# A change to a kernel

A Trainium2 kernel in raw Bass. Each change is traced through the code before it is run; then its result is given, and at the end why.

## The inputs

From the reference program:

~~~python
D_MODEL = 1024
BATCH = 1
SEQ = 512
DEPTH = 2
CHUNK = 64
Q_BLOCK = 128
N_MIXERS = 2
ATTN_HEADS = 8
ATTN_HEAD_DIM = 64
ATTN_WIDTH = ATTN_HEADS * 2 * ATTN_HEAD_DIM
ROPE_DIM = ATTN_HEAD_DIM // 4
ROPE_THETA = 500000.0
CONV_WIDTH = 3
CONV_CH = D_MODEL
D_FF = -(-8 * D_MODEL // (3 * 256)) * 256
ALPHA = (2 * DEPTH) ** 0.25
BETA = (8 * DEPTH) ** -0.25
N_ATTN_LAYERS = (DEPTH + 1) // 2
N_CONV_LAYERS = DEPTH // 2
LN_EPS = 1e-5
NEG_INF = -1e30
DEPTH_2 = 1
N_HEADS_ATTN = 8
N_KV_HEADS = 2
HEAD_DIM_ATTN = 64
ATTN_GROUP = N_HEADS_ATTN // N_KV_HEADS
WINDOW = 128
ATTN_BLOCK = WINDOW
N_REL_BUCKETS = 32
REL_MAX_DISTANCE = 128
N_HEADS_MLSTM = 4
HEAD_DIM_MLSTM = 128
MLSTM_CHUNK = 64
CONV_WIDTH_2 = 5
ATTN_Q_W = N_HEADS_ATTN * HEAD_DIM_ATTN
ATTN_KV_W = N_KV_HEADS * HEAD_DIM_ATTN
MLSTM_W = N_HEADS_MLSTM * HEAD_DIM_MLSTM
MLSTM_GATE_W = 2 * 2 * N_HEADS_MLSTM
MERGE_W = 2 * D_MODEL
D_IN_PROJ = sum(IN_SPLITS)
N_GROUPS = 4
EXPERTS_PER_GROUP = 8
TOP_K_EXPERT = 2
def setup_inputs(seed=0):
    out = dict(first_inputs(seed))
    for name, value in second_inputs(seed + 1).items():
        if name != "x":
            out[name + "_2"] = value
    return out
def setup_inputs(seed=0):
    import zlib
    import numpy as np
    out = dict(_drawn_inputs(seed))
    spreads = {}
    factors = {'attn_lambda_q2': 5.712,
     'attn_subln_g': 2.909,
     'norm1_g_2': 3.376,
     'attn_q_gain_2': 6.664,
     'attn_k_gain_2': 7.375,
     'attn_sink_2': 8.0,
     'mlstm_conv_b_2': 18.733,
     'mlstm_out_gain_2': 4.933,
     'merge_b_2': 7.072,
     'norm2_g_2': 2.704,
     'b_router_group_2': 3.343,
     'b_router_expert_2': 3.149}
    for name, (base, spread) in spreads.items():
        noise = np.random.default_rng([zlib.crc32(name.encode()), seed]).standard_normal(out[name].shape)
        drawn = base * np.exp(spread * noise) if base else spread * noise
        out[name] = __import__('jax').numpy.asarray(drawn.astype(out[name].dtype))
    for name, factor in factors.items():
        out[name] = (out[name] * factor).astype(out[name].dtype)
    return out
~~~

## The kernel

This version passes the check below. Parts that the changes do not touch are left out, as marked.

~~~python
import math
from contextlib import ExitStack, contextmanager
import numpy as np
import concourse.bass as bass
from concourse import mybir
F32 = mybir.dt.float32
F32R = mybir.dt.float32r
I32 = mybir.dt.int32
U32 = mybir.dt.uint32
ALU = mybir.AluOpType
ACT = mybir.ActivationFunctionType
AX_X = mybir.AxisListType.X
P = 128
SEQ = 512
TILES = SEQ // P
D = 1024
DC = D // P
BANKF = 512
HEADS = 8
# ... lines 20 to 26 left out
LN_EPS = 1e-5
# ... lines 28 to 56 left out
RING = 4
U1 = TILES * HEADS
# ... lines 59 to 72 left out
class Count:
    def __init__(self, sem):
        self.sem, self.start, self.n, self.first = sem, 0, 0, 0
    def add(self, k=1):
        self.n += k
        return self.now
    @property
    def now(self):
        return self.start + self.n
    def mod(self, m):
        return (self.first + self.n) % m
# ... lines 84 to 103 left out
def build(nc, A, out):
    ctx = ExitStack()
    with ctx:
# ... lines 107 to 113 left out
        def sem(name):
            return ctx.enter_context(nc.semaphore(name))
# ... lines 116 to 118 left out
        xhi = place("xhi", [P, DC, SEQ], F32R)
        xlo = place("xlo", [P, DC, SEQ], F32R)
# ... lines 121 to 126 left out
        ident = place("ident", [P, P], F32)
# ... lines 128 to 131 left out
        nmax = place("nmax", [P, 2, 2], F32)
        lsum = place("lsum", [P, 2, 2], F32)
# ... lines 134 to 137 left out
        vtok = place("vtok", [P, TILES, D], F32, aa)
        qk = place("qk", [P, 2, TILES, BANKF], F32, aa)
        prob = place("prob", [P, 2, 2, SEQ], F32, aa)
# ... lines 141 to 147 left out
        oss = place("oss", [P, U1], F32, aa)
        orstd = place("orstd", [P, U1], F32, aa)
        rl = place("rl", [P, U1, 2], F32, aa)
        ratio = place("ratio", [P, 2], F32, aa)
        gsub = place("gsub", [P, 2], F32, aa)
# ... lines 153 to 160 left out
        wo_hi = [place(f"wo_hi{i}", [P, 2, BANKF], F32R, [wo_at[i]])[:, :, :] for i in range(RING)]
        wo_lo = [place(f"wo_lo{i}", [P, 2, BANKF], F32R, [wo_at[i] + 4096])[:, :, :] for i in range(RING)]
# ... lines 163 to 251 left out
        before = gb[:, 1, 384:512]
# ... lines 253 to 255 left out
        g3 = place("g3", [P, D], F32, [af[0]])
        assert af[0] + 4096 <= nc.sbuf_usable_end and max(ad[0], at2[0], am[0]) <= nc.sbuf_usable_end
        assert max(aa[0], af[0], ac[0]) <= nc.sbuf_usable_end, (aa[0], af[0], nc.sbuf_usable_end)
        relrows = nc.dram_tensor("relrows", [HEADS, P * NREL], F32, kind="Internal").ap()
        y2d = nc.dram_tensor("y2d", [TOP * SEQ, D], F32, kind="Internal").ap()
        x2d = nc.dram_tensor("x2d", [SEQ, D], F32, kind="Internal").ap()
        ps = ctx.enter_context(nc.psum_tensor("ps", [P, 8, BANKF], F32))
# ... lines 263 to 265 left out
        w_used = sem("w_used")
        acc_free = sem("acc_free")
        tile_full = sem("tile_full")
# ... lines 269 to 281 left out
        rope_done = sem("rope_done")
        qk_turned = sem("qk_turned")
        s_full = sem("s_full")
        max_ready = sem("max_ready")
        exp_done = sem("exp_done")
        a_ready = sem("a_ready")
        a_turned = sem("a_turned")
        at_ready = sem("at_ready")
        o_full = sem("o_full")
        o_kept = sem("o_kept")
        o_sq = sem("o_sq")
# ... lines 293 to 298 stand in the diff
        side_ready = sem("side_ready")
        k_hi = sem("k_hi")
        k_lo = sem("k_lo")
        cw_in = sem("cw_in")
        rel_in = sem("rel_in")
        pool_step = sem("pool_step")
# ... lines 305 to 384 left out
        scr4 = scr[:, :, :].rearrange("p a (b n) -> p (a b) n", n=BANKF)
        def sc2(k, w):
            return scr[:, 0, (k % 2) * 512:(k % 2) * 512 + w]
        def pT2(k, w):
            return scr[:, 1, (k % 2) * 512:(k % 2) * 512 + w]
        cut = gb[:, 1, 0:2 * P].rearrange("p (d t) -> p d t", d=2)
        sw = [scr4, sw1[:, :, :]]
        relkept = qkT[:, HEADS:2 * HEADS, :]
# ... lines 393 to 398 stand in the diff
            pair = [0]
            loads = [Count(w_loaded[s]) for s in range(RING)]
            hi, lo = Count(w_hi), Count(w_lo)
            def slot_free(j, since=None):
                if since is None and j < RING:
                    return
                sp.wait_ge(w_hi, j - RING + 1)
                sp.wait_ge(w_lo, j - RING + 1)
            def load(parts):
                j = pair[0]
                slot_free(j)
                for dst, src in parts(j % RING):
                    sp.dma_start(dst, src).then_inc(w_loaded[j % RING], 16)
                pair[0] += 1
            def moe_loads(sp):
                wx = A["l_expert"]
                sp.wait_ge(w_used, pair[0])
# ... lines 416 to 429 left out
                for t in range(TILES):
                    for k in range(TOP):
                        sp.dma_start(wexp[2 * t + k][:, 0:D], y2d[k * SEQ + t * P:k * SEQ + (t + 1) * P, :]).then_inc(y_in[t], 16)
# ... lines 433 to 436 left out
            def rows_stream(w, chunks, tail, halves):
                steps = [(k, half) for k in range(0, chunks - tail, 2) for half in range(2)]
                steps += [(k, half) for half in halves for k in range(chunks - tail, chunks, 2)]
# ... lines 440 to 445 left out
            def looped(n, parts):
                j0 = pair[0]
                with sp.Fori(0, n) as g:
                    for u in range(RING):
# ... lines 450 to 452 left out
                        for dst, src in parts(g, u, s):
                            sp.dma_start(dst, src).then_inc(w_loaded[s], 16)
# ... lines 455 to 494 left out
        def _(act):
            loads = [Count(w_loaded[s]) for s in range(RING)]
            hi, step = Count(w_hi), Count(act_step)
            used = Count(w_used)
            xthi = Count(xt_hi)
            sd = Count(sd_ready)
            def split(cols=BANKF, dmas=1, behind=RING, dst=None):
                s = hi.mod(RING)
                act.wait_ge(w_loaded[s], loads[s].add(16 * dmas))
                if dst is None and hi.first + hi.n >= RING:
                    act.wait_ge(w_used, hi.now - (behind - 1))
                act.copy(whi[:, s, :, 0:cols] if dst is None else dst, wraw[:, s, :, 0:cols]).then_inc(w_hi, 1)
                hi.add()
            def xt_split(t):
                for b in range(2):
                    act.wait_ge(xt_full, xthi.now + 1)
                    act.copy(xhi[:, 4 * b:4 * b + 4, t * P:(t + 1) * P],
                             ps[:, 2 * t + b, :].rearrange("p (c n) -> p c n", c=4)).then_inc(xt_hi, 1)
                    xthi.add()
            def roots(t, kinds):
                for kind in kinds:
                    act.wait_ge(ms_ready, sd.now + 1)
                    act.activation(rstd[:, t:t + 1], mv[:, t, 1:2], ACT.Sqrt, bias=epsc[:, kind:kind + 1],
                                   scale=1.0 if kind == 0 else 1.0 / D).then_inc(sd_ready, 1)
                    sd.add()
            def norm_tail(next_split, kinds=(0,), order=(0, 1, 2, 3), split_tile=xt_split):
                roots(order[0], kinds)
                roots(order[1], kinds)
                split_tile(order[0])
                split_tile(order[1])
                roots(order[2], kinds)
                for _ in range(RING):
                    next_split()
                split_tile(order[2])
                roots(order[3], kinds)
                split_tile(order[3])
            act.dma_start(ident[:, :], A["c_ident"]).then_inc(const_in, 16)
# ... lines 532 to 536 left out
            act.dma_start(gsub[:, 0:1], A["attn_subln_g"][0].rearrange("(e a) -> e a", a=1)).then_inc(const_in, 16)
            act.dma_start(gb[:, 0, :], A["ln1_g"][0].partition_broadcast(P)).then_inc(gb_in, 16)
            act.dma_start(gb[:, 1, :], A["ln1_b"][0].partition_broadcast(P)).then_inc(gb_in, 16)
            act.dma_start(rows[0:BUCKETS + 1, 0, 0:HEADS], A["l_rel_table"]).then_inc(rel_in, 16)
            act.dma_start(rows[0:BUCKETS + 1, 1, :], A["c_buckets"]).then_inc(rel_in, 16)
            for _ in range(RING):
                split()
            for t in range(TILES):
                xt_split(t)
            act.wait_ge(rel_kept, 2)
            act.dma_start(relrows.rearrange("h (q c) -> q h c", c=NREL), relkept).then_inc(rel_stored, 16)
            for g in range(1, 6):
                for _ in range(4):
# ... lines 550 to 571 stand in the diff
                    act.wait_ge(a_turned, u + 1)
                    if u >= 2:
                        act.wait_ge(o_full, u - 1)
                    act.copy(attnT[:, u % 2, 0:nk], ps[:, 4 + u % 2, 0:nk]).then_inc(at_ready, 1)
                if k >= 4:
                    u = k - 4
                    b, h = divmod(u, HEADS)
                    act.wait_ge(o_kept, u + 1)
                    if u:
# ... lines 581 to 595 stand in the diff
            free.add(6)
            def next_norm(g, b):
                act.dma_start(gb[:, 0, :], g.partition_broadcast(P)).then_inc(gb_in, 16)
                if b is not None:
                    act.dma_start(gb[:, 1, :], b.partition_broadcast(P)).then_inc(gb_in, 16)
            def product_groups(n, dmas, cols, take, keep, next_split):
                per = {c: RING for c in (hi, used)} | {c: 1 for c in (free, kh, side)}
                per |= {c: 16 * dmas for c in loads}
                def body(g, following):
                    for _ in range(RING):
                        following()
                    act.wait_ge(w_used, used.add(RING))
                    act.wait_ge(acc_free, free.now)
                    par = free.mod(2)
                    take(par).then_inc(side_ready, 1)
                    side.add()
                    act.wait_ge(acc_free, free.add())
                    keep(g).then_inc(k_hi, 1)
                    kh.add()
                groups(act, n - 1, per, lambda g: body(g, lambda: split(cols=cols, dmas=dmas)))
                body(n - 1, next_split)
            def ffn(next_split, kinds=(0,)):
                product_groups(
                    FC // 2, 2, BANKF,
                    lambda par: act.activation(scr[:, 0, :], ps[:, 4 * par:4 * par + 2, :].rearrange("p b n -> p (b n)"), ACT.Silu),
                    lambda g: act.copy(hhi[:, bass.ds(g * 2, 2), :].rearrange("p c n -> p (c n)"), scr[:, 1, :]),
                    lambda: split())
                first = hi.now - RING
                for _ in range(FC - 3 * RING):
                    split()
                for i in range(RING):
                    act.wait_ge(w_used, first + 2 * (i + 1))
                    split(dst=down_hi[i])
                for _ in range(RING):
                    split(behind=2 * RING)
                used.add(FC)
                norm_tail(next_split, kinds)
            norm_tail(lambda: split(dmas=2, behind=2 * RING))
            next_norm(A["ln2_g"][0], A["ln2_b"][0])
            ffn(lambda: split(cols=3 * P, dmas=3, behind=2 * RING))
# ... lines 636 to 655 left out
            def root2(cols):
                act.wait_ge(n2_ms, n2s.now + 1)
                act.activation(ds2[:, 0:cols], ds2[:, 0:cols], ACT.Sqrt).then_inc(n2_sd, 1)
# ... lines 659 to 667 left out
            for d in range(2):
                f = slice(64 * d + 32, 64 * d + 36)
                act.wait_ge(gate_arg, d + 1)
                act.activation(rows[f, 1, :], rows[f, 1, :], ACT.Exp).then_inc(gate_exp, 1)
            for d in range(2):
                f = slice(64 * d + 32, 64 * d + 36)
                act.wait_ge(gate_exp, d + 1)
                act.activation(rows[f, 2, :], rows[f, 1, :], ACT.Ln, bias=1.0).then_inc(gate_ln, 1)
# ... lines 676 to 679 left out
            def side_kept(g):
                act.wait_ge(w_used, first + 4 * (g + 1))
# ... lines 682 to 688 left out
            def keep_probs(j):
# ... lines 690 to 694 left out
                act.copy(pT2(j, w), ps[:, 2, 0:w]).then_inc(c2_keptT, 1)
            for k in range(U1 + 2):
# ... lines 697 to 700 left out
                if k < U1:
# ... lines 702 to 706 left out
                    act.activation(sc2(k, w), sc2(k, w), ACT.Exp, bias=nmax[:, 0, k % 2:k % 2 + 1],
                                   accum_out=lsum[:, 0, k % 2:k % 2 + 1]).then_inc(c2_exp, 1)
                    act.activation(lsum[:, 1, k % 2:k % 2 + 1], vecs[:, V_SINK + h:V_SINK + h + 1], ACT.Exp,
                                   bias=nmax[:, 0, k % 2:k % 2 + 1]).then_inc(c2_exp, 1)
# ... lines 711 to 714 left out
                if 10 <= k < 14:
                    for n in range(2 * (k - 10), 2 * (k - 10) + 2):
                        act.wait_ge(conv_done, n + 1)
                        act.activation(qkm[:, n, :], qkm[:, n, :], ACT.Silu, bias=vecs[:, V_CONVB + n:V_CONVB + n + 1]).then_inc(conv_silu, 1)
                if k >= 2 and k % HEADS == 1:
                    n = (k - 2) // HEADS
                    act.wait_ge(c2_out, k - 1)
                    act.copy(q2T[:, :, n * P:(n + 1) * P], ps[:, 3, :].rearrange("p (c n) -> p c n", n=P)).then_inc(ya_kept, 1)
            used.add(4 * len(PARTS))
            act.wait_ge(cols_kept, 2)
            act.activation(enm[:, :, :], enm[:, :, :], ACT.Exp).then_inc(enm_ready, 1)
            def weigh(u):
                h, d = divmod(u, 2)
                act.wait_ge(diag_ready, u + 1)
                for si in range(TILES):
# ... lines 730 to 732 left out
                    if t1 > t0:
                        act.activation(wt[:, si, t0:t1], ps[:, 4 + u % 2, t0:t1], ACT.Exp,
                                       bias=acol[:, si, 64 * d + h:64 * d + h + 1]).then_inc(wt_part, 1)
                    dia = slice(si * P, (si + 1) * P)
                    act.activation(wt[:, si, dia], diag[:, u % 2, dia], ACT.Exp,
                                   bias=acol[:, si, 64 * d + h:64 * d + h + 1]).then_inc(wt_ready, 1)
# ... lines 739 to 762 left out
            act.activation(ds2[:, 16:32], ds2[:, 16:32], ACT.Sqrt, bias=epsc[:, 1:2], scale=1.0 / P).then_inc(hm_sd, 1)
            for h in range(MH):
                act.wait_ge(hm_turned, h + 1)
                act.activation(xhi[:, 4 + h, :], ps[:, 4 + h, :], ACT.Identity, scale=vecs[:, V_OG + h:V_OG + h + 1]).then_inc(ym_hi, 1)
            for half in range(2):
# ... lines 768 to 770 left out
                act.copy(uhi[:, 4 * half:4 * half + 4, :], mgs[:, 4 * half:4 * half + 4, :]).then_inc(u_hi, 1)
# ... lines 772 to 782 left out
            act.activation(earg[:, :, :], earg[:, :, :], ACT.Exp).then_inc(e_exp, 1)
            act.wait_ge(routed, 1)
            more = act.value_load(be[0:1, UNITS:UNITS + 1], min_val=EXPERTS // 2 - 1, max_val=PAIRS - 1)
            def keep_tokens(n):
                act.wait_ge(xg_turned, n + 1)
                act.copy(mx[:, :, :].rearrange("p (b c) n -> p b (c n)", b=2), ps[:, 4:6, :]).then_inc(mx_ready, 1)
# ... lines 789 to 800 left out
        def _(pool):
            lo = Count(w_lo)
            def split(cols=BANKF, dst=None):
                s = lo.mod(RING)
                pool.wait_ge(w_hi, lo.now + 1)
                h, l = dst or (whi[:, s, :, 0:cols], wlo[:, s, :, 0:cols])
                pool.tensor_tensor(l, wraw[:, s, :, 0:cols], h.bitcast(F32), ALU.subtract).then_inc(w_lo, 1)
                lo.add()
            def extra_splits(his, los):
                for dst in zip(his, los):
                    split(dst=dst)
            def splits(n, cols=BANKF):
                with turns(pool, n // RING, {lo: RING}):
                    for _ in range(RING):
                        split(cols)
# ... lines 816 to 822 stand in the diff
            splits(DC * 4, 3 * P)
            extra_splits(cout_hi, cout_lo)
            splits(RING)
            splits(FC // 2 * 4 + FC - 2 * RING)
            extra_splits(down_hi, down_lo)
            splits(RING)
# ... lines 829 to 837 left out
            pool.tensor_tensor(gwlo[:, :, :, 0:4], g4, gwhi[:, :, :, 0:4].bitcast(F32), ALU.subtract).then_inc(gw_split, 1)
            splits(4, 2 * KVW)
            splits(4 * 8)
            pool.wait_ge(w_used, lo.now)
            pool.wait_ge(ya_kept, TILES)
            for u in range(2 * MH):
                if u < 4:
                    pool.tensor_copy(xhi[:, u, :], q2T[:, u, :]).then_inc(ya_hi, 1)
                    pool.wait_ge(ya_hi, u + 1)
                    pool.tensor_tensor(xlo[:, u, :], q2T[:, u, :], xhi[:, u, :].bitcast(F32), ALU.subtract).then_inc(ya_lo, 1)
                else:
                    split()
# ... lines 850 to 854 left out
            pool.tensor_tensor(rwlo[:, :, :], rwraw[:, :, :], rwhi[:, :, :].bitcast(F32), ALU.subtract).then_inc(rw_split, 1)
            pool.wait_ge(w_lo, lo.now)
            pool.wait_ge(w_used, lo.now)
# ... lines 858 to 868 left out
            def column(m, n):
                if steps.n or not isinstance(n, int):
                    pool.wait_ge(idx_now, steps.now)
                pool.tensor_copy(nowi[:, m, 0:1], idx[:, m, bass.ds(n, 1)]).then_inc(idx_now, 1)
                pool.wait_ge(idx_now, steps.add())
                pool.tensor_tensor(mark[:, :], ident[:, 0:1], ident[:, 0:1], ALU.mult).then_inc(idx_now, 1)
# ... lines 875 to 894 left out
        def _(dve):
            step = Count(dve_step)
            used, free, tfull = Count(w_used), Count(acc_free), Count(tile_full)
            ms, xn, xtlo = Count(ms_ready), Count(xn_ready), Count(xt_lo)
            gbs = Count(gb_in)
            def run(ins, count=step):
                ins.then_inc(count.sem, 1)
                dve.wait_ge(count.sem, count.add())
            relk = Count(rel_kept)
            def xt_low(t):
                for b in range(2):
                    dve.wait_ge(xt_hi, xtlo.now + 1)
                    hiv, lov = (x[:, 4 * b:4 * b + 4, t * P:(t + 1) * P] for x in (xhi, xlo))
# ... lines 908 to 913 left out
            def ln_rest(t, last=None):
# ... lines 915 to 920 left out
                dve.wait_ge(sd_ready, ms.now)
# ... lines 922 to 925 left out
            def norm_stage(chunks, half, rest, tail=2 * RING, order=(0, 1, 2, 3)):
                end = used.add(chunks)
                for n, t in enumerate(order[:3]):
                    dve.wait_ge(tile_full, tfull.add())
# ... lines 930 to 932 left out
                    if n:
                        xt_low(order[n - 1])
                t = order[3]
                dve.wait_ge(w_used, end - tail // 2)
                half(t, 0)
                xt_low(order[2])
                dve.wait_ge(w_used, end)
# ... lines 940 to 943 left out
            run(dve.memset(epsc[:, 0:1], LN_EPS))
# ... lines 945 to 952 left out
            def rope(g):
                v = qk[:, g % 2, :, :]
                dve.wait_ge(w_used, used.add(DC // 2))
# ... lines 956 to 962 left out
                run(dve.tensor_tensor(x1, r[:, 0, :, :], r[:, 1, :, :], ALU.subtract))
                run(dve.tensor_tensor(x2, r[:, 2, :, :], r[:, 3, :, :], ALU.add), ropes)
            ropes = Count(rope_done)
            def keep_turned(g):
                dve.wait_ge(qk_turned, g + 1)
                run(dve.tensor_scalar(qkT[:, 4 * g:4 * g + 4, :], ps[:, 4 * (g % 2):4 * (g % 2) + 4, :],
                                      DH ** -0.5 if g < 2 else 1.0, None, ALU.mult), free)
            rope(0)
            for g in range(1, 4):
                if g == 3:
                    dve.wait_ge(rel_stored, 16)
# ... lines 974 to 983 stand in the diff
            run(dve.tensor_reduce(lams[:, 0:2], lamv[:, 0::2, :], AX_X, ALU.add), lp)
            dve.wait_ge(lam_exp, 1)
            run(dve.tensor_tensor(lams[:, 4:5], lams[:, 3:4], lams[:, 2:3], ALU.subtract))
            run(dve.tensor_scalar(lams[:, 5:6], lams[:, 4:5], LAM_INIT, None, ALU.subtract))
            run(dve.tensor_scalar(gsub[:, 1:2], gsub[:, 0:1], 1.0 - LAM_INIT, None, ALU.mult))
            mx, ar, ok = Count(max_ready), Count(a_ready), Count(o_kept)
            oms, onr, olr = Count(oms_ready), Count(on_ready), Count(ol_ready)
            def peak(u):
                nk = (u // HEADS + 1) * P
                bk = 2 * (u % 2)
                dve.wait_ge(s_full, u + 1)
                run(dve.memset(ps[0:CHUNK, bk:bk + 2, nk - CHUNK:nk], NEG))
                run(dve.tensor_reduce(nmax[:, u % 2, :], ps[:, bk:bk + 2, 0:nk], AX_X, ALU.max, negate=True), mx)
            def mix(u):
                nk = (u // HEADS + 1) * P
                q = u % 2
                dve.wait_ge(exp_done, 2 * u + 2)
                run(dve.reciprocal(rl[:, u, :], lsum[:, q, :]))
                run(dve.scalar_tensor_tensor(ratio[:, q:q + 1], lsum[:, q, 0:1], lams[:, 5:6], rl[:, u, 1:2], ALU.mult, ALU.mult))
                if u >= 2:
                    dve.wait_ge(a_turned, u - 1)
                run(dve.scalar_tensor_tensor(attn[:, q, 0:nk], prob[:, q, 1, 0:nk], ratio[:, q:q + 1],
                                             prob[:, q, 0, 0:nk], ALU.mult, ALU.add), ar)
            def keep_o(u):
                b, h = divmod(u, HEADS)
                dve.wait_ge(o_full, u + 1)
                run(dve.tensor_scalar(otok[:, b, h * P:(h + 1) * P], ps[:, 6 + u % 2, 0:P], rl[:, u, 0:1], None, ALU.mult), ok)
            peak(0)
            for k in range(U1 + 3):
                if 1 <= k <= U1:
# ... lines 1014 to 1042 stand in the diff
                def body(g):
                    par = free.mod(2)
                    dve.wait_ge(w_used, used.add(RING))
                    dve.wait_ge(side_ready, side.add())
                    run(make(g, par), free)
                    dve.wait_ge(k_hi, kh.add())
                    run(low(g), kl)
                groups(dve, n, {used: RING, side: 1, kh: 1, free: 1, kl: 1} | per_step, body)
            per_step = {}
            def ffn(rest=ln_rest):
                product_groups(
# ... lines 1054 to 1056 left out
                    lambda g: dve.tensor_tensor(hlo[:, bass.ds(g * 2, 2), :].rearrange("p c n -> p (c n)"), scr[:, 1, :],
                                                hhi[:, bass.ds(g * 2, 2), :].rearrange("p c n -> p (c n)").bitcast(F32),
                                                ALU.subtract))
# ... lines 1060 to 1073 left out
            product_groups(
                DC, gated,
                lambda g: dve.tensor_tensor(ylo[:, bass.ds(g, 1), :].rearrange("p c n -> p (c n)"), scr[:, 1, 0:SEQ],
                                            yhi[:, bass.ds(g, 1), :].rearrange("p c n -> p (c n)").bitcast(F32), ALU.subtract))
            gb_due[0] = 32
            norm_stage(DC, ln_half, ln_rest, order=CONV_ORDER)
            per_step = {}
            def rms_scale(t, gain):
                h, x = hres[:, t, :], scr[:, t % 2, :]
                dve.wait_ge(sd_ready, ms.now)
                run(dve.reciprocal(rstd[:, t:t + 1], rstd[:, t:t + 1]))
# ... lines 1085 to 1098 left out
            def head_norm(v, s, n, cols):
# ... lines 1100 to 1102 left out
                dve.wait_ge(n2_sd, n2m.now)
                run(dve.reciprocal(ds2[:, 0:n], ds2[:, 0:n]))
                return ds2[:, 0:n].unsqueeze(2).to_broadcast([P, n, DH2])
            dve.wait_ge(w_used, used.add(4))
# ... lines 1107 to 1111 left out
            dve.wait_ge(w_used, used.add(4))
# ... lines 1113 to 1158 left out
            dve.wait_ge(w_used, used.add(4))
# ... lines 1160 to 1163 left out
            dve.wait_ge(relb_in, 16 * HEADS)
            for k in range(U1):
# ... lines 1166 to 1170 left out
                if ENDED.get(k) == KM:
                    dve.wait_ge(w_used, first + 4)
                    for b in range(MH):
                        run(dve.tensor_copy(cpad[1][:, b, PADT:PADT + SEQ], ps[:, 4 + b, :]), bf)
                if ENDED.get(k) == VM:
                    dve.wait_ge(w_used, first + 8)
# ... lines 1177 to 1257 left out
            for half in range(2):
                ga_, gm_ = mgs[:, 4 * half:4 * half + 4, :], mgs[:, 8 + 4 * half:12 + 4 * half, :]
                for g in (ga_, gm_):
                    par = free.mod(2)
                    dve.wait_ge(w_used, used.add(2))
# ... lines 1263 to 1334 left out
            mine = rs[:, 3:6:2, 0, :]
# ... lines 1336 to 1392 left out
            for t in range(TILES):
                dve.wait_ge(y_in[t], 32)
                for k in range(TOP):
                    run(dve.scalar_tensor_tensor(hres[:, t, :], wexp[2 * t + k][:, 0:D],
                                                 wk[:, k, t:t + 1], hres[:, t, :], ALU.mult, ALU.add), xn if k else step)
        @block.tensor
        def _(pe):
            pair = Count(w_used)
            xt = Count(xt_full)
            free, klo, xlow, xnr = Count(acc_free), Count(k_lo), Count(xt_lo), Count(xn_ready)
            def pair_ready(ahead=0):
                pe.wait_ge(w_lo, pair.now + 1 + ahead)
            def three(dst, ahi, alo, bhi, blo, start, stop):
                pe.matmul(dst, ahi, bhi, start=start, stop=False)
                pe.matmul(dst, ahi, blo, start=False, stop=False)
                return pe.matmul(dst, alo, bhi, start=False, stop=stop)
            def turn(t, src):
                for c in range(DC):
                    mm = pe.transpose(ps[:, 2 * t + c // 4, (c % 4) * P:(c % 4 + 1) * P], src[:, c * P:(c + 1) * P], ident[:, :])
                    if c % 4 == 3:
                        mm.then_inc(xt_full, 1)
                        xt.add()
            def turn_normed(t, source=None):
                src = source(t) if source else hres[:, t, :]
                for b in range(2):
                    pe.wait_ge(xn_ready, xnr.add())
                    for c in range(4 * b, 4 * b + 4):
# ... lines 1420 to 1426 stand in the diff
                    if u == 2:
                        pe.wait_ge(xt_lo, xlow.now)
                    s = pair.mod(RING)
                    for c in range(2):
                        k = 2 * u + c
                        for t in range(TILES):
                            tok = slice(t * P, (t + 1) * P)
                            mm = three(ps[:, 4 * par + t, 0:cols], xhi[:, k, tok], xlo[:, k, tok],
# ... lines 1435 to 1440 stand in the diff
                    pe.wait_ge(acc_free, free.now - 1)
                for u in range(chunks // 2):
                    pair_ready()
                    if u == 2:
                        pe.wait_ge(xt_lo, xlow.now)
                    s = pair.mod(RING)
                    for c in range(2):
                        k = 2 * u + c
                        for b in range(banks):
                            f = slice(b * P, (b + 1) * P)
                            mm = three(ps[:, 4 * par + b, :], whi[:, s, c, f], wlo[:, s, c, f],
                                       xhi[:, first + k, :], xlo[:, first + k, :], k == 0, k == chunks - 1)
                    mm.then_inc(w_used, 1)
                    pair.add()
                    if between and u == 0:
                        between()
                free.add()
            def ffn(source=None, middle=RING):
                groups(pe, FC // 2, {pair: RING, free: 1}, lambda g: feature_group(4))
                base = klo.now
# ... lines 1461 to 1467 stand in the diff
                        tok = slice(t * P, (t + 1) * P)
                        mm = three(ps[:, 2 * t + half, :], ahi[:, k0 + c, tok], alo[:, k0 + c, tok],
                                   bhi[:, c, :], blo[:, c, :], k0 + c == 0, k0 + c == chunks - 1)
                    return mm
                ring = lambda n: (whi[:, (pair.mod(RING) + n) % RING, :, :], wlo[:, (pair.mod(RING) + n) % RING, :, :])
                pe.wait_ge(acc_free, free.now - 1)
                late = (free.first + free.n - 1) % 2
                if chunks > tail:
                    for tiles in ((2 - 2 * late, 3 - 2 * late), (2 * late, 2 * late + 1)):
                        for n in range(2):
                            pair_ready(n)
                            if tiles[0] == 2 * late:
                                pe.wait_ge(acc_free, free.now)
                            for t in tiles:
                                ready(0, t)
                                mm = products(t, n, 0, *ring(n))
                            if tiles[0] == 2 * late:
                                mm.then_inc(w_used, 1)
                    pair.add(2)
                    for k0 in range(2, chunks - tail, 2):
                        for half in range(2):
                            pair_ready()
                            ready(k0, 0)
                            for t in range(TILES):
                                mm = products(t, half, k0, *ring(0))
                            mm.then_inc(w_used, 1)
                            pair.add()
                ks = range(chunks - tail, chunks, 2)
                steps = [(half, k0) for half in halves for k0 in ks]
                kept = list(extra) + [ring(len(extra) + n) for n in range(RING)] if halves[0] == 1 else [ring(n) for n in range(RING)] + list(extra)
                steps = [(n, half, k0, kept[n]) for n, (half, k0) in enumerate(steps)]
                for p, t in enumerate(order):
                    pe.wait_ge(acc_free, free.now - (1 if chunks <= tail and t // 2 != late else 0))
                    mine = steps if p < 3 else sorted(steps, key=lambda a: (a[1], a[0]))
                    for m, (n, half, k0, (bhi, blo)) in enumerate(mine):
                        if p == 0:
                            pair_ready(n)
                        ready(k0, t)
                        mm = products(t, half, k0, bhi, blo)
                        if p == 3:
# ... lines 1508 to 1515 stand in the diff
                turn_normed(order[3], source)
                pe.wait_ge(xt_lo, xlow.add(2 * TILES) - 1)
            pe.wait_ge(rel_in, 32)
            for h in range(HEADS):
                mm = pe.matmul(ps[:, h, :], rows[0:BUCKETS + 1, 0, h:h + 1].to_broadcast([BUCKETS + 1, P]),
                               rows[0:BUCKETS + 1, 1, :], start=True, stop=True)
                if h % 4 == 3:
                    mm.then_inc(rel_full, 1)
            pe.wait_ge(rel_kept, 2)
            pe.wait_ge(const_in, 16 * 8)
            pe.wait_ge(x_in, 16)
# ... lines 1527 to 1546 stand in the diff
                if u >= 2:
                    pe.wait_ge(exp_done, 2 * (u - 1))
                for c in range(2):
                    part = slice(c * DH, (c + 1) * DH)
# ... lines 1551 to 1556 stand in the diff
                    pe.wait_ge(at_ready, u - 1)
                for j in range(u // HEADS + 1):
                    mm = pe.transpose(ps[:, 4 + u % 2, j * P:(j + 1) * P], attn[:, u % 2, j * P:(j + 1) * P], ident[:, :])
                mm.then_inc(a_turned, 1)
            def values(u):
                b, h = divmod(u, HEADS)
                pe.wait_ge(at_ready, u + 1)
                if u >= 2:
                    pe.wait_ge(o_kept, u - 1)
                for j in range(b + 1):
# ... lines 1567 to 1588 stand in the diff
            row_sums(yhi, ylo, DC, list(zip(cout_hi, cout_lo)), order=CONV_ORDER,
                     ready=lambda k, t: pe.wait_ge(k_lo, base + k + 2))
            klo.add(DC)
            normed = lambda t: scr[:, t % 2, :]
            ffn(normed, middle=6)
            def token_cols(cols):
                if free.first + free.n >= 2:
                    pe.wait_ge(acc_free, free.now - 1)
                token_group(cols)
                free.add()
            token_cols(QW)
            token_cols(2 * KVW)
            def part(g, u, c, banks, token=False):
# ... lines 1602 to 1604 left out
                for b in range(4):
# ... lines 1606 to 1610 left out
                    f = slice(b * P, (b + 1) * P)
                    if token:
                        mm = three(ps[:, banks + b, :], xhi[:, k, f], xlo[:, k, f], whi[:, s, c, :], wlo[:, s, c, :], k == 0, k == DC - 1)
                    else:
                        mm = three(ps[:, banks + b, :], whi[:, s, c, f], wlo[:, s, c, f], xhi[:, k, :], xlo[:, k, :], k == 0, k == DC - 1)
                if c == 1:
                    mm.then_inc(w_used, 1)
                    pair.add()
            pe.wait_ge(acc_free, free.now - 1)
# ... lines 1620 to 1622 left out
            pe.wait_ge(acc_free, free.now)
            pe.wait_ge(n2_done, 1)
            for c in range(4):
                for t in range(TILES):
                    mm = pe.transpose(ps[:, 4 + c, t * P:(t + 1) * P], qn[:, t, c * P:(c + 1) * P], ident[:, :])
# ... lines 1628 to 1742 left out
            row_sums(uhi, ulo, DC, [], normed, halves=(0, 1), middle=2,
                     ready=lambda k, t: pe.wait_ge(u_lo, k // 4 + 1))
            pe.wait_ge(xt_lo, xlow.now)
# ... lines 1746 to 1823 left out
    half, exact = BUCKETS // 2, BUCKETS // 4
# ... lines 1825 to 1851 left out
        np.repeat(a.astype(np.float32).reshape(TILES, P, 1, HALF), 8, axis=2).transpose(1, 0, 2, 3))
# ... lines 1853 to 1896 left out
~~~

## The check

Each version is built for the chip and then run in the instruction-level simulator with its race detector on. The run must end, and the outputs must be finite and agree with the reference within bounds. A version can fail by a data race, a semaphore race, a deadlock, NaN or inf, wrong values, a read of memory that it has not written, or a refusal by the build. The simulator fills memory that was never written with NaN and refuses most reads of bytes that still belong to an earlier tile.

## Change 1, to the kernel above

~~~diff
--- before.py
+++ after.py
@@ -293,6 +293,10 @@
         oms_ready = sem("oms_ready")
         osd_ready = sem("osd_ready")
         on_ready = sem("on_ready")
+        on_front = sem("on_front")
+        on_pool = sem("on_pool")
+        v_kept = sem("v_kept")
+        orecip = sem("orecip")
         on_turned = sem("on_turned")
         oh_ready = sem("oh_ready")
         ol_ready = sem("ol_ready")
@@ -393,6 +397,10 @@
         otok = qk[:, :, :, :].rearrange("p a t n -> p (a t n)").rearrange("p (b d) -> p b d", d=D)
         wq = A["attn_w_qkv"][0].rearrange("(k p) n -> p k n", p=P)
         wo = A["attn_w_o"][0].rearrange("(k p) n -> p k n", p=P)
+        def scaled_o(b, h0, h1):
+            o = otok[:, b, h0 * P:h1 * P].rearrange("p (h e) -> p h e", e=P)
+            r = orstd[:, b * HEADS + h0:b * HEADS + h1].unsqueeze(2).to_broadcast([P, h1 - h0, P])
+            return o, o, r
         block = ctx.enter_context(nc.Block())
         @block.sync
         def _(sp):
@@ -550,22 +558,38 @@
                     split()
             act.wait_ge(lam_prod, 1)
             act.activation(lams[:, 2:4], lams[:, 0:2], ACT.Exp).then_inc(lam_exp, 1)
-            for _ in range(RING):
-                split()
-            act.wait_ge(rope_done, 4)
-            split(dst=wo_hi[0])
-            split(dst=wo_hi[1])
+            def exps(u):
+                nk = (u // HEADS + 1) * P
+                act.wait_ge(max_ready, u + 1)
+                if u >= 2:
+                    act.wait_ge(a_ready, u - 1)
+                for c in range(2):
+                    act.activation(prob[:, u % 2, c, 0:nk], ps[:, 2 * (u % 2) + c, 0:nk], ACT.Exp,
+                                   bias=nmax[:, u % 2, c:c + 1],
+                                   accum_out=lsum[:, u % 2, c:c + 1]).then_inc(exp_done, 1)
+            def keep_turned_o(b):
+                for half in range(2):
+                    act.wait_ge(on_turned, 2 * b + half + 1)
+                    act.activation(xhi[:, 4 * half:4 * half + 4, b * P:(b + 1) * P],
+                                   ps[:, 2 * b + half, :].rearrange("p (c n) -> p c n", c=4),
+                                   ACT.Identity, scale=gsub[:, 1:2]).then_inc(oh_ready, 1)
+            for u in range(4):
+                exps(u)
+            act.wait_ge(w_used, 24)
+            act.copy(vtok[:, 2:4, BANKF:D], ps[:, 6:8, :]).then_inc(v_kept, 1)
             for k in range(U1 + 4):
-                if k < U1:
-                    u = k
-                    nk = (u // HEADS + 1) * P
-                    act.wait_ge(max_ready, u + 1)
-                    if u >= 2:
-                        act.wait_ge(a_ready, u - 1)
-                    for c in range(2):
-                        act.activation(prob[:, u % 2, c, 0:nk], ps[:, 2 * (u % 2) + c, 0:nk], ACT.Exp,
-                                       bias=nmax[:, u % 2, c:c + 1],
-                                       accum_out=lsum[:, u % 2, c:c + 1]).then_inc(exp_done, 1)
+                if 4 <= k < U1:
+                    exps(k)
+                if k in (4, 6, 8, 10):
+                    split()
+                if k == 12:
+                    act.wait_ge(rope_done, 4)
+                    split(dst=wo_hi[0])
+                if k == 14:
+                    split(dst=wo_hi[1])
+                if k == U1:
+                    act.wait_ge(oms_ready, 1)
+                    act.activation(orstd[:, 0:3 * HEADS], oss[:, 0:3 * HEADS], ACT.Sqrt).then_inc(osd_ready, 1)
                 if 1 <= k <= U1:
                     u = k - 1
                     nk = (u // HEADS + 1) * P
@@ -581,15 +605,13 @@
                         act.wait_ge(o_sq, u)
                     act.activation(osq[:, :], otok[:, b, h * P:(h + 1) * P], ACT.Square,
                                    accum_out=oss[:, u:u + 1]).then_inc(o_sq, 1)
+            keep_turned_o(0)
             split(dst=wo_hi[2])
             split(dst=wo_hi[3])
-            act.wait_ge(oms_ready, 1)
-            act.activation(orstd[:, :], oss[:, :], ACT.Sqrt).then_inc(osd_ready, 1)
-            for b in range(TILES):
-                act.wait_ge(on_turned, b + 1)
-                act.activation(xhi[:, :, b * P:(b + 1) * P].rearrange("p (b c) n -> p b c n", b=2),
-                               ps[:, 2 * b:2 * b + 2, :].rearrange("p b (c n) -> p b c n", c=4),
-                               ACT.Identity, scale=gsub[:, 1:2]).then_inc(oh_ready, 1)
+            act.wait_ge(oms_ready, 2)
+            act.activation(orstd[:, 3 * HEADS:4 * HEADS], oss[:, 3 * HEADS:4 * HEADS], ACT.Sqrt).then_inc(osd_ready, 1)
+            for b in range(1, TILES):
+                keep_turned_o(b)
             used.add(24 + 8)
             free, kh = Count(acc_free), Count(k_hi)
             side = Count(side_ready)
@@ -816,7 +838,13 @@
                 for _ in range(n % RING):
                     split(cols)
             splits(6 * 4 + 4)
-            extra_splits(wo_hi, wo_lo)
+            extra_splits(wo_hi[0:2], wo_lo[0:2])
+            pool.wait_ge(orecip, 1)
+            pool.wait_ge(o_kept, 3 * HEADS)
+            pool.tensor_tensor(*scaled_o(0, 4, 8), ALU.mult).then_inc(on_pool, 1)
+            for b in range(1, 3):
+                pool.tensor_tensor(*scaled_o(b, 0, 8), ALU.mult).then_inc(on_pool, 1)
+            extra_splits(wo_hi[2:4], wo_lo[2:4])
             splits(FC // 2 * 4 + FC - 2 * RING)
             extra_splits(down_hi, down_lo)
             splits(RING)
@@ -974,10 +1002,8 @@
                 keep_turned(g - 1)
                 rope(g)
             keep_turned(3)
-            for g in range(4, 6):
-                dve.wait_ge(w_used, used.add(DC // 2))
-                run(dve.tensor_copy(vtok[:, :, (g - 4) * BANKF:(g - 3) * BANKF],
-                                    ps[:, 4 * (g % 2):4 * (g % 2) + 4, :]), free)
+            dve.wait_ge(w_used, used.add(DC // 2))
+            run(dve.tensor_copy(vtok[:, :, 0:BANKF], ps[:, 0:4, :]), free)
             lp = Count(lam_prod)
             for n in range(2):
                 run(dve.tensor_tensor(lamv[:, 2 * n, :], lamv[:, 2 * n, :], lamv[:, 2 * n + 1, :], ALU.mult))
@@ -1014,29 +1040,34 @@
                     mix(k - 1)
                 if k + 1 < U1:
                     peak(k + 1)
+                if k == 2:
+                    dve.wait_ge(w_used, used.add(DC // 2))
+                    run(dve.tensor_copy(vtok[:, 0:2, BANKF:D], ps[:, 4:6, :]), free)
                 if k >= 3:
                     keep_o(k - 3)
+                if k == U1 - 1:
+                    dve.wait_ge(o_sq, 3 * HEADS)
+                    run(dve.tensor_scalar(oss[:, 0:3 * HEADS], oss[:, 0:3 * HEADS], 1.0 / P, LN_EPS, ALU.mult, ALU.add), oms)
+                if k == U1:
+                    dve.wait_ge(osd_ready, 1)
+                    run(dve.reciprocal(orstd[:, 0:3 * HEADS], orstd[:, 0:3 * HEADS]), Count(orecip))
+                    run(dve.tensor_tensor(*scaled_o(0, 0, 4), ALU.mult), Count(on_front))
+            def o_low(b):
+                for half in range(2):
+                    dve.wait_ge(oh_ready, 2 * b + half + 1)
+                    hiv = xhi[:, 4 * half:4 * half + 4, b * P:(b + 1) * P]
+                    lov = xlo[:, 4 * half:4 * half + 4, b * P:(b + 1) * P]
+                    run(dve.scalar_tensor_tensor(lov, ps[:, 2 * b + half, :].rearrange("p (c n) -> p c n", c=4), gsub[:, 1:2],
+                                                 hiv.bitcast(F32), ALU.mult, ALU.subtract), olr)
+            o_low(0)
+            last = slice(3 * HEADS, 4 * HEADS)
             dve.wait_ge(o_sq, U1)
-            run(dve.tensor_scalar(oss[:, :], oss[:, :], 1.0 / P, LN_EPS, ALU.mult, ALU.add), oms)
-            dve.wait_ge(osd_ready, 1)
-            run(dve.reciprocal(orstd[:, :], orstd[:, :]))
-            def scale_o(b):
-                oh = otok[:, b, :].rearrange("p (h e) -> p h e", e=P)
-                run(dve.tensor_tensor(oh, oh, orstd[:, b * HEADS:(b + 1) * HEADS].unsqueeze(2).to_broadcast([P, HEADS, P]), ALU.mult), onr)
-            def o_low(b):
-                dve.wait_ge(oh_ready, b + 1)
-                hiv = xhi[:, :, b * P:(b + 1) * P].rearrange("p (b c) n -> p b c n", b=2)
-                lov = xlo[:, :, b * P:(b + 1) * P].rearrange("p (b c) n -> p b c n", b=2)
-                run(dve.scalar_tensor_tensor(lov, ps[:, 2 * b:2 * b + 2, :].rearrange("p b (c n) -> p b c n", c=4), gsub[:, 1:2],
-                                             hiv.bitcast(F32), ALU.mult, ALU.subtract), olr)
-            scale_o(0)
-            scale_o(1)
-            o_low(0)
-            scale_o(2)
-            o_low(1)
-            scale_o(3)
-            o_low(2)
-            o_low(3)
+            run(dve.tensor_scalar(oss[:, last], oss[:, last], 1.0 / P, LN_EPS, ALU.mult, ALU.add), oms)
+            dve.wait_ge(osd_ready, 2)
+            run(dve.reciprocal(orstd[:, last], orstd[:, last]))
+            run(dve.tensor_tensor(*scaled_o(3, 0, 8), ALU.mult), onr)
+            for b in range(1, TILES):
+                o_low(b)
             norm_stage(DC, ln_half, ln_rest)
             side, kh, kl = Count(side_ready), Count(k_hi), Count(k_lo)
             def product_groups(n, make, low):
@@ -1420,7 +1451,7 @@
                         mm = pe.transpose(ps[:, 2 * t + b, (c % 4) * P:(c % 4 + 1) * P], src[:, c * P:(c + 1) * P], ident[:, :])
                     mm.then_inc(xt_full, 1)
                     xt.add()
-            def token_group(cols=BANKF, chunks=DC):
+            def token_group(cols=BANKF, chunks=DC, between=None):
                 par = free.mod(2)
                 for u in range(chunks // 2):
                     pair_ready()
@@ -1435,6 +1466,8 @@
                                        whi[:, s, c, 0:cols], wlo[:, s, c, 0:cols], k == 0, k == chunks - 1)
                     mm.then_inc(w_used, 1)
                     pair.add()
+                    if between:
+                        between(u)
             def feature_group(banks, chunks=DC, first=0, between=None):
                 par = free.mod(2)
                 if free.first + free.n >= 2:
@@ -1461,7 +1494,7 @@
                 row_sums(hhi, hlo, FC, list(zip(down_hi, down_lo)), source, middle=middle,
                          ready=lambda k, t: pe.wait_ge(k_lo, base + k // 2 + 1))
                 klo.add(FC // 2)
-            def row_sums(ahi, alo, chunks, extra, source=None, ready=None, halves=(1, 0), order=(0, 1, 2, 3), middle=RING):
+            def row_sums(ahi, alo, chunks, extra, source=None, ready=None, halves=(1, 0), order=(0, 1, 2, 3), middle=RING, turn_next=None):
                 tail = RING + len(extra)
                 def products(t, half, k0, bhi, blo):
                     for c in range(2):
@@ -1508,8 +1541,10 @@
                             mm.then_inc(w_used, 1)
                             if m == middle - 1:
                                 turn_normed(order[2], source)
-                    if p < 3:
-                        mm.then_inc(tile_full, 1)
+                        if p < 3 and m == len(mine) - 1:
+                            mm.then_inc(tile_full, 1)
+                        if turn_next and p < 3 and m == middle - 1:
+                            turn_next(p + 1)
                     if p in (1, 2):
                         turn_normed(order[p - 1], source)
                 pair.add(tail)
@@ -1527,20 +1562,6 @@
             for t in range(TILES):
                 turn(t, hres[:, t, :])
             pe.wait_ge(xt_lo, xlow.add(2 * TILES))
-            for g in range(6):
-                if g >= 2:
-                    pe.wait_ge(acc_free, g - 1)
-                token_group()
-                free.add()
-                if 1 <= g <= 4:
-                    q = g - 1
-                    pe.wait_ge(rope_done, q + 1)
-                    for c in range(4):
-                        for t in range(TILES):
-                            mm = pe.transpose(ps[:, 4 * (q % 2) + c, t * P:(t + 1) * P],
-                                              qk[:, q % 2, t, c * P:(c + 1) * P], ident[:, :])
-                    mm.then_inc(qk_turned, 1)
-            pe.wait_ge(acc_free, 6)
             def scores(u):
                 b, h = divmod(u, HEADS)
                 nk = (b + 1) * P
@@ -1551,6 +1572,26 @@
                     mm = pe.matmul(ps[:, 2 * (u % 2) + c, 0:nk], qkT[part, h, b * P:(b + 1) * P],
                                    qkT[part, HEADS + h, 0:nk], start=True, stop=True)
                 mm.then_inc(s_full, 1)
+            def turn_rotated(q):
+                pe.wait_ge(rope_done, q + 1)
+                for c in range(4):
+                    for t in range(TILES):
+                        mm = pe.transpose(ps[:, 4 * (q % 2) + c, t * P:(t + 1) * P],
+                                          qk[:, q % 2, t, c * P:(c + 1) * P], ident[:, :])
+                mm.then_inc(qk_turned, 1)
+            def first_scores(u):
+                if u == 0:
+                    pe.wait_ge(acc_free, 5)
+                if u in (0, 2):
+                    scores(u)
+                    scores(u + 1)
+            for g in range(6):
+                if g >= 2:
+                    pe.wait_ge(acc_free, g - 1)
+                token_group(between=lambda u: turn_rotated(g - 1) if 1 <= g <= 4 and u == 1 else first_scores(u) if g == 5 else None)
+                free.add()
+            pe.wait_ge(acc_free, 6)
+            pe.wait_ge(v_kept, 1)
             def turn_probs(u):
                 pe.wait_ge(a_ready, u + 1)
                 if u >= 2:
@@ -1567,22 +1608,31 @@
                     mm = pe.matmul(ps[:, 6 + u % 2, 0:P], attnT[:, u % 2, j * P:(j + 1) * P],
                                    vtok[:, j, h * P:(h + 1) * P], start=(j == 0), stop=(j == b))
                 mm.then_inc(o_full, 1)
-            scores(0)
             for k in range(U1 + 2):
-                if k + 1 < U1:
+                if 4 <= k + 1 < U1:
                     scores(k + 1)
                 if 1 <= k <= U1:
                     turn_probs(k - 1)
                 if k >= 2:
                     values(k - 2)
-            pe.wait_ge(o_kept, U1)
-            for b in range(TILES):
-                pe.wait_ge(on_ready, b + 1)
-                for h in range(HEADS):
-                    mm = pe.transpose(ps[:, 2 * b + h // 4, (h % 4) * P:(h % 4 + 1) * P], otok[:, b, h * P:(h + 1) * P], ident[:, :])
-                mm.then_inc(on_turned, 1)
-            pe.wait_ge(acc_free, free.now)
-            row_sums(xhi, xlo, DC, list(zip(wo_hi, wo_lo)), halves=(0, 1), ready=lambda k, t: pe.wait_ge(ol_ready, t + 1))
+            def turn_o(b):
+                pe.wait_ge(exp_done, 2 * U1)
+                pe.wait_ge(at_ready, U1)
+                if b == 3:
+                    pe.wait_ge(o_kept, U1)
+                for half in range(2):
+                    if b == 3:
+                        pe.wait_ge(on_ready, 1)
+                    elif b == 0 and half == 0:
+                        pe.wait_ge(on_front, 1)
+                    else:
+                        pe.wait_ge(on_pool, b + 1)
+                    for h in range(4 * half, 4 * half + 4):
+                        mm = pe.transpose(ps[:, 2 * b + half, (h % 4) * P:(h % 4 + 1) * P], otok[:, b, h * P:(h + 1) * P], ident[:, :])
+                    mm.then_inc(on_turned, 1)
+            turn_o(0)
+            row_sums(xhi, xlo, DC, list(zip(wo_hi, wo_lo)), halves=(0, 1), turn_next=turn_o,
+                     ready=lambda k, t: pe.wait_ge(ol_ready, 2 * t + k // 4 + 1))
             ffn()
             groups(pe, DC, {pair: RING, free: 1}, lambda g: feature_group(3))
             base = klo.now
~~~

### Trace

1. Hunks in order.
- Semaphores `on_front`, `on_pool`, `v_kept`, `orecip` are added.
- `scaled_o(b, h0, h1)` is added, over otok and orstd.
- ACT: four ring splits move to k = 4, 6, 8, 10 and wo_hi[0:2] to k = 12, 14. exps(0..3) run before the loop. One vtok quarter is copied from banks 6, 7. The root splits into 24 + 8 columns, and kept turned blocks go by half (banks 2b + half).
- Pool: extra splits are cut 2 + 2, with three otok multiplies between them.
- DVE: vtok copies are cut, oss/orstd are processed in two parts, and `o_low` goes by half.
- PE: `token_group` gets `between`. `row_sums` gets `turn_next` and a moved `tile_full` increment. Rotated transposes and scores 0..3 move inside groups, and `turn_o` replaces the block loop.

2. Do the rotated transposes hit the open group's banks? Group g=1 uses banks 4-7 and `turn_rotated(0)` writes banks 0-3 after `rope_done` 1. Group g=4 uses 0-3 and q=3 uses 4-7 after `rope_done` 4. Group g=5 waits `acc_free` 4, which keep_turned(3) raises. The banks are disjoint, and the lambda runs before g changes. Closed.

3. Scores inside group 5 (banks 4-7). At u=0 PE waits `acc_free` 5, raised by the DVE copy of ps[:, 0:4] after w_used 20, so banks 0-3 are free and qkT is complete. scores(0) and scores(1) follow. At u=2, scores(2) waits exp_done 2 and scores(3) waits exp_done 4.
- DVE: peak(0), peak(1), mix(0), peak(2), mix(1), peak(3), then w_used 24.
- ACT: exps(0), exps(1), exps(2) on a_ready 1, exps(3) on a_ready 2, then w_used 24.
- peak(3) needs s_full 4, which needs exp_done 4, which needs max_ready 2. No cycle exists.
- nmax[:, 1] is rewritten by peak(3) only after mix(1) waited exp_done 4.
Closed.

4. vtok. Columns 0:512 come from DVE (acc_free 5). Rows 0:2 of the upper half come from DVE banks 4, 5 (acc_free 6), and rows 2:4 from ACT banks 6, 7 (`v_kept`). PE waits `acc_free` 6 and `v_kept` 1 before turn_probs(0) writes bank 4. The two readers use different banks. Closed.

5. Middle trip, k=4. PE issued scores(4) at its k=3 after exp_done 6, given by exps(2). ACT exps(4) waits max_ready 5 and a_ready 3; DVE at k=3 gives both, mix(2) needing a_turned 1. ACT split 24 waits w_used 21 and finds 24. Pool's split waits w_hi 25. Closed.

6. Early statistics. DVE at k=31 waits o_sq 24 (ACT k=27) and sets oms to 1. ACT at k=32 takes the root and gives osd 1. DVE at k=32 does keep_o(29), then the reciprocal and `on_front`. ACT's wait at k=32 needs only DVE k=31, whose keep_o(28) needs PE values(28) at k=30 and at_ready 29 from ACT k=29. No cycle. Could Pool overwrite otok while Square reads it? `orecip` follows o_sq 24, which covers blocks 0-2. DVE takes heads 0-3 of block 0 and Pool heads 4-7, so the bytes are disjoint. Pool operands are in SBUF only. Closed.

7. `turn_o(0)` waits exp_done 64 and at_ready 32, then on_front 1 and on_pool 1. Banks 0, 1 are free after exps(30). `on_turned` becomes 2; ACT raises oh_ready to 2; DVE's `o_low(0)` raises ol_ready to 2.

8. `row_sums` for this call: chunks = 8, tail = RING + 4 = 8, order (0,1,2,3), middle = 4, eight steps per tile.
- p=0: m=0 needs ol_ready 1 and writes bank 0, already read. m=2 (k0=4) needs ol_ready 2, so half 1 from m=4 finds bank 1 read. At m=3 `turn_next(1)` writes banks 2, 3 after on_pool 2.
- n=6 needs w_lo 31. ACT splits wo_hi[2] right after keep_turned_o(0), and Pool follows its three multiplies. Satisfied.
- The last m raises tile_full to 1.

9. p=1. m=0 needs ol_ready 3. DVE passes o_sq 32, oms 2 and osd 2, scales block 3, and then runs o_low(1) once ACT has kept block 1 (on_turned 3, 4 exist). At m=3 `turn_next(2)` raises on_turned to 6. The last m raises tile_full to 2. Then come the unchanged lines `if p in (1, 2): turn_normed(order[p - 1], source)`, which is turn_normed(0): `pe.wait_ge(xn_ready, xnr.add())`, a wait for xn_ready 1.

10. Who raises xn_ready at that point? The first normalisation is DVE's `norm_stage(DC, ln_half, ln_rest)`. DVE reaches it only after `for b in range(1, TILES): o_low(b)`. o_low(2) passes: turn_o(2) was issued at p=1, m=3, and ACT keeps it. o_low(3) waits `oh_ready` 7. ACT's keep_turned_o(3) waits `on_turned` 7. That increment comes from `turn_o(3)`, called only as `turn_next(p + 1)` with p=2, m=3. On PE's in-order stream that lies after turn_normed(0).

11. Could anything else break the cycle? The body of `ln_rest` is partly left out, but it waits `dve.wait_ge(sd_ready, ms.now)`. That root comes from ACT's `norm_tail`, itself after keep_turned_o(3). So tile 0 cannot be normalised before block 3 is turned, whichever engine finishes it. Could xn_ready already be 1? `xnr` starts at 0, this is its first turn_normed, and the input tiles went through `turn(t, hres...)`, which takes no xn wait. In the old code all four blocks were turned before `row_sums`, so o_low(3) never depended on p=2. The cycle stands:
- PE waits for xn_ready 1, from DVE.
- DVE waits for oh_ready 7, from ACT.
- ACT waits for on_turned 7, from PE.

12. Remaining places. The `tile_full` increment still sits on the last matmul of p<3. Other `row_sums` calls pass no turn_next. Banks 4, 5 for turn_o(2) are covered by at_ready 32, and banks 6, 7 by o_kept 32. `on_pool` increments come from one engine's queue. No race was found.

13. Weighing: steps 2 to 8 close, and nothing fails before the first output projection. Steps 9 to 11 give a wait cycle independent of timing. The forecast is that PE, DVE and ACT stop for ever after the second token tile of that projection.

Verdict before the run: it deadlocks (chance of passing: 3 in 100).

### Result

The version deadlocked.

~~~text
DeadlockException: Deadlock detected!
simulate(): machine quiescent with 32 timeline(s) still parked — deadlock:
  core 0 I-1428: parked on SemWait { wait: SyncWait { sync_type: semaphore, id: 140, ant_name: Some("on_turned"), wait_mode: sem_ge_imm, wait_value: Some(7), wait_reg: None }, receive_overhead_ns: 8 }
  core 0 I-2781: parked on SemWait { wait: SyncWait { sync_type: semaphore, id: 104, ant_name: Some("w_hi"), wait_mode: sem_ge_reg, wait_value: None, wait_reg: Some("Pool_tmp_2778") }, receive_overhead_ns: 35 }
  core 0 I-280: parked on SemWait { wait: SyncWait { sync_type: semaphore, id: 104, ant_name: Some("w_hi"), wait_mode: sem_ge_reg, wait_value: None, wait_reg: Some("SP_tmp_277") }, receive_overhead_ns: 0 }
[cut]
~~~

## Trying a fix

Steps 9 to 11 found this fault: I-1428 is parked on `on_turned` 7, block 3's first turned half; the listed `w_hi` waits likely follow it. `turn_o(3)` must precede `turn_normed(0)`, so it moves to the end of p = 1, leaving `turn_o(1)` and `turn_o(2)` interleaved.

~~~diff
--- before.py
+++ after.py
@@ -1544,6 +1544,8 @@
                         if p < 3 and m == len(mine) - 1:
                             mm.then_inc(tile_full, 1)
-                        if turn_next and p < 3 and m == middle - 1:
+                        if turn_next and p < 2 and m == middle - 1:
                             turn_next(p + 1)
+                    if turn_next and p == 1:
+                        turn_next(3)
                     if p in (1, 2):
                         turn_normed(order[p - 1], source)
~~~

`turn_o(3)` needs `on_ready` 1, which DVE gives before `o_low(1)`, and banks 6 and 7, free after `o_kept` 32. `on_turned` thus reaches 8 before PE waits for `xn_ready` 1, so ACT and DVE reach the normalisation. Four calls and all semaphore totals remain. The risk is a race or aliasing fault in left-out lines that the deadlock hid; the earlier steps close, so passing is likely. Chance of passing: 85 in 100.

The patched version passed the check.

The pass confirms that the wait cycle is gone and that no further fault showed in the simulator; the patched version was not run on a chip. The patch cures the fault by issue order alone. It gives up the interleaving of `turn_o(3)` with tile 2's products, while `turn_o(1)` and `turn_o(2)` stay inside theirs. Another place to mend is the `turn_normed(0)` call, which could be held back until `turn_o(3)` has been issued at p=2.

## Why change 1 failed

The deciding rule comes from the code: each engine executes its own waits in stream order. Before the change PE turned all four blocks ahead of `row_sums`, so no wait inside it could hold back a block. The Trainium skill's architecture page gives each engine its own instruction stream, synchronised only through semaphores, so a chip would hang too (not run).

The trace in hindsight. The trace's forecast was right, by the true cause. Step 10 decided it, with step 9 giving the position of `turn_normed(0)` and step 11 closing the escape through `ln_rest`. Steps 10 and 11 touch `norm_stage` and `ln_rest`, whose bodies are partly left out, so that the first `xn_ready` increment comes from there is an inference. Given that, the printed order of `o_low` before `norm_stage` is enough, and the passing patch bears it out. The failing run fits the reading that the moved scores and splits of steps 3 and 5 complete. The pass of the patched version bears out, for the simulator, the reading of steps 2 to 8 and 12.

To carry over. When a batch of producer steps is interleaved into a later loop, check that its last step is issued before the first wait in that stream whose signal depends, through the other engines' program order, on the whole batch.
